# A change to a kernel

A Trainium2 kernel in raw Bass. Each change is traced through the code before it is run; then its result is given, and at the end why.

## The inputs

From the reference program:

~~~python
D_MODEL = 1024
BATCH = 1
SEQ = 512
DEPTH = 1
CHUNK = 64
N_MEM = 256
A_HEADS = 8
A_HEAD_DIM = 64
A_WIDTH = A_HEADS * A_HEAD_DIM
DECAY_LORA = 64
AAA_LORA = 64
GATE_LORA = 128
LNX_EPS = 64e-5
B_BLOCKS = 8
B_WIDTH = 512
B_BLOCK_DIM = B_WIDTH // B_BLOCKS
B_CONV = 4
LRU_C = 8.0
X_HEADS = 4
X_HEAD_DIM = D_MODEL // X_HEADS
D_FF = 2816
FFN_CONV = 3
NORM_EPS = 1e-6
RWKV_COLS = 3 * A_WIDTH + DECAY_LORA + AAA_LORA + GATE_LORA
P_IN = RWKV_COLS + 2 * B_WIDTH + 2 * D_MODEL
DEPTH_2 = 2
DEEPNORM_ALPHA = (2 * DEPTH_2) ** 0.25
DEEPNORM_BETA = (8 * DEPTH_2) ** -0.25
LN_EPS = 1e-5
RMS_EPS = 1e-6
NUM_BUCKETS = 32
REL_MAX_DIST = 2048
REL_HEADS = 4
GDN_HEADS = 6
GDN_DK = 128
GDN_DV = 128
GDN_CONV = 4
GDN_CHUNK = 64
GDN_QK = GDN_HEADS * GDN_DK
GDN_V = GDN_HEADS * GDN_DV
SWA_CONFIGS = ((128, 1), (512, 4), (2048, 16))
SWA_GROUPS = len(SWA_CONFIGS)
SWA_HEADS = 4
SWA_HEAD_DIM = 64
SWA_BLOCK = 128
SWA_QKV = SWA_GROUPS * SWA_HEADS * SWA_HEAD_DIM
DIFF_HEADS = 4
def setup_inputs(seed=0):
    out = dict(first_inputs(seed))
    for name, value in second_inputs(seed + 1).items():
        if name != "x":
            out[name + "_2"] = value
    return out
def setup_inputs(seed=0):
    import zlib
    import numpy as np
    out = dict(_drawn_inputs(seed))
    spreads = {}
    factors = {'k_k': 8.0,
     'k_a': 2.711,
     'lnx_g': 3.281,
     'lnx_b': 8.0,
     'conv_b_b': 3.028,
     'b_rg_a': 8.0,
     'b_rg_x': 8.0,
     'norm_x_g': 8.0,
     'norm_mem_g': 6.599,
     'ffn_conv_b': 4.787,
     'rel_bias_2': 4.539,
     'gdn_norm_w_2': 5.49,
     'diff_lambda_2': 8.0,
     'diff_norm_w_2': 6.988,
     'gla_w_gate_2': 3.25,
     'gla_b_gate_2': 8.0,
     'gla_norm_w_2': 7.445,
     'ffn_conv_b_2': 6.484}
    for name, (base, spread) in spreads.items():
        noise = np.random.default_rng([zlib.crc32(name.encode()), seed]).standard_normal(out[name].shape)
        drawn = base * np.exp(spread * noise) if base else spread * noise
        out[name] = jnp.asarray(drawn.astype(out[name].dtype))
    for name, factor in factors.items():
        out[name] = (out[name] * factor).astype(out[name].dtype)
    return out
~~~

## The kernel

This version passes the check below. Parts that the changes do not touch are left out, as marked.

~~~python
from contextlib import ExitStack, contextmanager
import math
import numpy as np
import concourse.bass as bass
from concourse import mybir
F32 = mybir.dt.float32
F32R = mybir.dt.float32r
ALU = mybir.AluOpType
ACT = mybir.ActivationFunctionType
AX_X = mybir.AxisListType.X
P = 128
S, D = 512, 1024
NT, ND = S // P, D // P
NMEM = 256
A_HEADS, A_DIM, A_WIDTH = 8, 64, 512
NA = A_WIDTH // P
# ... lines 17 to 21 left out
RWKV_BLOCKS = (3 * A_WIDTH + 64 + 64 + 128) // P
# ... lines 23 to 32 left out
RAW, SPLIT, CHUNK = 3, 4, 8 * P
# ... lines 34 to 52 left out
    which = np.concatenate(parts)
    pad = -len(which) % 512
    which = np.concatenate([which, np.full(pad, 32)])
    return (which[None, :] == np.arange(33)[:, None]).astype(np.float32), [int(a) for a in at]
class Steps:
    def __init__(self, eng, sem):
        self.eng, self.sem, self.n = eng, sem, 0
# ... lines 60 to 62 left out
    def wait(self):
        self.eng.wait_ge(self.sem, self.n)
# ... lines 65 to 97 left out
class Weights:
    def __init__(self, nc, mem, plan, A):
        self.nc = nc
        self.raw = [mem(f"w_raw{i}", P, CHUNK) for i in range(RAW)]
        self.high = [mem(f"w_high{i}", P, CHUNK, dtype=F32R) for i in range(SPLIT)]
        self.low = [mem(f"w_low{i}", P, CHUNK, dtype=F32R) for i in range(SPLIT)]
        self.landed = [nc.alloc_semaphore(f"w_landed{i}") for i in range(RAW)]
        self.used, self.high_done, self.low_done = (nc.alloc_semaphore(f"w_{n}") for n in ("used", "high", "low"))
        self.free = [nc.alloc_semaphore(f"bank_free{i}") for i in range(BANKS)]
        self.source, self.order, self.after, self.unit, self.groups = [], {}, {}, {}, {}
        self.begin, self.finish, self.whole, self.arrived = {}, {}, {}, [0] * RAW
        self.units = self.loads = self.highs = self.lows = 0
        for run in plan:
# ... lines 111 to 119 left out
            elif len(run) > 2:
                for g, (first, blocks, tiles) in enumerate(run[1]):
                    self.rows(A, name, g, first, blocks, tiles)
# ... lines 123 to 134 left out
        self.after[name, n] = len(self.source)
# ... lines 136 to 138 left out
    def rows(self, A, name, g, first, blocks, tiles):
        kc = 8 // blocks
        for part in range(blocks):
            self.order[name, g, part] = len(self.source)
            self.source.append([A[name][n, :, part * kc:(part + 1) * kc, :] for n in range(first, first + blocks)])
        self.after[name, g] = len(self.source)
# ... lines 145 to 149 left out
    def load(self, sp, end):
        while self.loads < min(len(self.source), end):
            c = self.loads
            if c >= RAW:
                sp.wait_ge(self.low_done, c - RAW + 1)
            at = 0
            for src in self.source[c]:
                w = src.shape[1] * P
                sp.dma_start(self.raw[c % RAW][:, at:at + w].rearrange("p (k f) -> p k f", f=P), src).then_inc(
                    self.landed[c % RAW], 16)
                at += w
            self.arrived[c % RAW] += 16 * len(self.source[c])
            self.whole[c] = self.arrived[c % RAW]
            self.loads += 1
    def split_high(self, act, end):
        while self.highs < min(len(self.source), end):
            c = self.highs
            act.wait_ge(self.landed[c % RAW], self.whole[c])
            if c >= SPLIT:
                act.wait_ge(self.used, c - SPLIT + 1)
            w = self.words(c)
# ... lines 171 to 182 stand in the diff
    def first(self, name):
        return self.begin[name]
    def end(self, name):
        return self.finish[name]
    def ahead(self, name, n):
        return self.after[name, n] + SPLIT
    def wait(self, eng, name, n):
        eng.wait_ge(self.used, self.after[name, n])
# ... lines 191 to 194 left out
    def evacuated(self, eng, *key):
        u = self.unit[key]
        eng.wait_ge(self.free[u % BANKS], u // BANKS + 1)
    def emptied(self, eng, name, blocks):
        for n in range(max(0, blocks - BANKS), blocks):
            self.evacuated(eng, name, n)
# ... lines 201 to 204 left out
    def sums(self, pe, PS, name, group, high, low, ready=None):
# ... lines 206 to 211 left out
        first = 8 * group[0][1]
        for j in range(min(8, depth - first)):
            k = first + j
            if ready is not None:
                pe.wait_ge(ready, k + 1)
            for n, part in group:
# ... lines 218 to 220 left out
                wh, wl = (w[c % SPLIT][:, j * P:(j + 1) * P] for w in (self.high, self.low))
# ... lines 222 to 225 left out
                if j == min(8, depth - first) - 1:
                    last.then_inc(self.used, 1)
    def sums_rows(self, pe, PS, name, g, tokens, high, low):
        nc = self.nc
        first, blocks, tiles = self.groups[name][g]
        kc = 8 // blocks
        for t in range(tiles):
            self.take(pe, name, g, t)
        for part in range(blocks):
            c = self.order[name, g, part]
            pe.wait_ge(self.low_done, c + 1)
            for j in range(kc):
                k = part * kc + j
                wh, wl = (w[c % SPLIT][:].rearrange("p (n k f) -> p n k f", f=P, k=kc)[:, :, j, :]
                          for w in (self.high, self.low))
                for t in range(tiles):
                    out = self.bank(PS, name, g, t)[:, 0:blocks * P]
# ... lines 243 to 248 left out
        self.nc, self.x, self.gain, self.high, self.low = nc, x, gain, high, low
        self.S = {n: R[prefix + n] for n in FOLD}
# ... lines 251 to 262 left out
    def pool(self, pool, k):
        pool.wait_ge(self.S["sq_ok"], k + 1)
        if k == 0:
            self.nc.gpsimd.tensor_copy(self.acc[:], self.sq[0][:]).then_inc(self.S["acc_ok"], 1)
        else:
            pool.wait_ge(self.S["acc_ok"], k)
            self.nc.gpsimd.tensor_tensor(self.acc[:], self.acc[:], self.sq[k % 2][:], ALU.add).then_inc(
                self.S["acc_ok"], 1)
# ... lines 271 to 285 left out
        self.nc, self.x, self.ready, self.gain, self.bias, self.high, self.low = nc, x, ready, gain, bias, high, low
        self.S = {n: R[prefix + n] for n in LN}
# ... lines 288 to 316 left out
    def pool(self, pool, k):
        gp = self.nc.gpsimd
        pool.wait_ge(self.S["zc_ok"], k + 1)
        if k == 0:
            gp.tensor_copy(self.sum[:], self.x[:, 0, :]).then_inc(self.S["sum_ok"], 1)
            pool.wait_ge(self.S["sq_ok"], 1)
            gp.tensor_copy(self.squares[:], self.sq[0][:]).then_inc(self.S["squares_ok"], 1)
        else:
            pool.wait_ge(self.S["sum_ok"], k)
            gp.tensor_tensor(self.sum[:], self.sum[:], self.x[:, k, :], ALU.add).then_inc(self.S["sum_ok"], 1)
            pool.wait_ge(self.S["sq_ok"], k + 1)
            pool.wait_ge(self.S["squares_ok"], k)
            gp.tensor_tensor(self.squares[:], self.squares[:], self.sq[k % 2][:], ALU.add).then_inc(
                self.S["squares_ok"], 1)
# ... lines 331 to 395 left out
def split_low(nc, dve, src, high, low, k, high_done, done):
    dve.wait_ge(high_done, k + 1)
    nc.vector.tensor_tensor(low[:, k, :], src[:, k, :], high[:, k, :].bitcast(F32), ALU.subtract).then_inc(done, 1)
def trios(blocks):
    return [[(n, 0) for n in blocks[0:3]]] + [[(n, 0)] for n in blocks[3:]]
# ... lines 401 to 449 left out
def unit_lower_inverse(nc, C, PS, MT, TT, T, BT, W1, heads):
    groups = [(0, heads // 2), (heads // 2, heads)]
    with stage(nc, "first", "masked", "bt_sums", "bt_ready", "t_sums", "tt_ready") as (
            block, first, masked, bt_sums, bt_ready, t_sums, tt_ready):
        G = len(groups)
        @block.gpsimd
        def _(pool):
            for level in range(1, LEVELS):
                for g, (a, b) in enumerate(groups):
# ... lines 459 to 464 left out
        def _(pe):
            for g, (a, b) in enumerate(groups):
                pe.wait_ge(first, 2 * g + 2)
# ... lines 468 to 470 left out
            for level in range(1, LEVELS):
                for g, (a, b) in enumerate(groups):
# ... lines 473 to 481 left out
                for g, (a, b) in enumerate(groups):
# ... lines 483 to 490 left out
        def _(act):
            for level in range(LEVELS):
                for g, (a, b) in enumerate(groups):
# ... lines 494 to 499 left out
        def _(dve):
            for g, (a, b) in enumerate(groups):
                n = b - a
                nc.vector.tensor_tensor(TT[:, a:b, :], MT[:, a:b, :],
                                        C["level_mask"][:, 0:1, :].broadcast_to([P, n, P]), ALU.mult).then_inc(first, 1)
                dve.wait_ge(first, 2 * g + 1)
                nc.vector.tensor_tensor(TT[:, a:b, :], TT[:, a:b, :],
                                        C["ident"][:, None, :].broadcast_to([P, n, P]), ALU.add).then_inc(first, 1)
# ... lines 508 to 510 left out
            for level in range(1, LEVELS):
                for g, (a, b) in enumerate(groups):
# ... lines 513 to 519 left out
def attention(nc, C, PS, items, width, values):
    with stage(nc, "scores_ready", "logits_ready", "max_ready", "exp_ready", "probs_ready", "turned", "turned_sb",
# ... lines 522 to 567 left out
        def _(dve):
# ... lines 569 to 585 left out
            for t in range(N + 1):
                if t < N:
# ... lines 588 to 591 left out
                    for i, (c, w, bank, pc, bias) in enumerate(it["logits"]):
# ... lines 593 to 603 left out
                    for i, (a, b) in enumerate(it["softmaxes"]):
# ... lines 605 to 612 left out
        def _(act):
            for t in range(N + 2):
                if t < N:
                    it, par = items[t], t % 2
                    act.wait_ge(max_ready, t + 1)
                    for i, (a, b) in enumerate(it["softmaxes"]):
# ... lines 619 to 652 left out
def project(nc, W, PS, name, src, evac):
    who, emit = evac
    blocks, width = len(W.groups[name]), src.shape[2]
    with stage(nc, "high_ok", "low_ok", "own") as (block, high_ok, low_ok, own), Memory(nc) as mem:
        high, low = [mem(n, P, src.shape[1], width, dtype=F32R) for n in ("act_high", "act_low")]
        @block.sync
        def _(sp):
            W.load(sp, W.end(name) + SPLIT + RAW)
# ... lines 661 to 664 left out
        def read(eng, n, steps):
            W.wait(eng, name, n)
            W.freed(emit(n, W.bank(PS, name, n)[:, 0:width], steps), name, n)
        @block.scalar
        def _(act):
            steps = Steps(act, own)
            W.split_high(act, W.first(name) + SPLIT)
            for k in range(src.shape[1]):
                split_high(nc, act, src, high, k, high_ok)
            for n in range(blocks):
                W.split_high(act, W.ahead(name, n))
                if who == "scalar":
                    read(act, n, steps)
            if who == "scalar":
                W.emptied(act, name, blocks)
# ... lines 680 to 690 stand in the diff
                W.emptied(dve, name, blocks)
def project_rows(nc, W, PS, name, src, dst):
    with stage(nc, "high_ok", "low_ok") as (block, high_ok, low_ok), Memory(nc) as mem:
        high, low = [mem(n, P, ND, src.shape[2], dtype=F32R) for n in ("act_high", "act_low")]
        @block.sync
        def _(sp):
            W.load(sp, W.end(name) + SPLIT + RAW)
# ... lines 698 to 703 left out
        def _(act):
            W.split_high(act, W.first(name) + SPLIT)
            for k in range(ND):
                split_high(nc, act, src, high, k, high_ok)
            for g, (first, blocks, tiles) in enumerate(W.groups[name]):
                W.split_high(act, W.ahead(name, g))
                W.wait(act, name, g)
                for t in range(tiles):
                    W.freed(nc.scalar.activation(
                        dst[:, first:first + blocks, t, :],
                        W.bank(PS, name, g, t)[:, 0:blocks * P].rearrange("p (n f) -> p n f", f=P), ACT.Copy),
                        name, g, t)
# ... lines 716 to 726 stand in the diff
    ld, cu, kn, bv = LD[:, :, t], CU[:, :, t], KN[:, :, t], BV[:, :, t]
    with Memory(nc) as mem:
        R0, A0 = mem("r_start", P, NA, P), mem("a_start", P, NA, P)
# ... lines 730 to 733 left out
        with stage(nc, "exponent", "expd", "own_v", "own_a") as (block, exponent, expd, own_v, own_a), \
# ... lines 735 to 737 left out
            end = CU[:, :, n * P + P - 1:n * P + P].broadcast_to([P, NA, P])
            @block.vector
            def _(dve):
# ... lines 741 to 743 left out
                steps(nc.vector.tensor_tensor(X[3][:], end, cu, ALU.subtract))
# ... lines 745 to 770 left out
        with stage(nc, "scored", "kept", "turned", "rows_ready") as (block, scored, kept, turned, rows_ready):
            @block.tensor
            def _(pe):
                for i, (left, right, _, _) in enumerate(pairs):
# ... lines 775 to 783 left out
                for i, src in enumerate((v, KE, BE)):
# ... lines 785 to 788 left out
            def _(act):
                for i, dst in enumerate((VT, KET, BET)):
# ... lines 791 to 794 left out
            def _(dve):
                for i, (_, _, dst, mask) in enumerate(pairs):
# ... lines 797 to 931 left out
def gdn_chunk(nc, C, PS, QKV, BETA, GAM, ST, O, n):
# ... lines 933 to 936 left out
    with Memory(nc) as mem:
# ... lines 938 to 941 left out
        with stage(nc, "spread", "act_done", "dve_done", "own_v", "own_a") as (
# ... lines 943 to 952 left out
            def _(act):
                steps = Steps(act, own_a)
                act.wait_ge(spread, 1)
                for g, (a, b) in enumerate(groups):
# ... lines 957 to 966 left out
            def _(dve):
# ... lines 968 to 971 left out
                for g, (a, b) in enumerate(groups):
# ... lines 973 to 986 left out
        with stage(nc, "scored", "own_v") as (block, scored, own_v):
# ... lines 988 to 996 left out
            def _(dve):
                steps = Steps(dve, own_v)
                dve.wait_ge(scored, 1)
                for g, (a, b) in enumerate(groups):
# ... lines 1001 to 1010 left out
                steps.one(nc.vector.tensor_tensor(MT[:], MT[:], C["before"][:, None, :].broadcast_to([P, H, P]), ALU.mult))
# ... lines 1012 to 1014 left out
        with stage(nc, "sums", "read", "state") as (block, sums, read, state), Memory(nc) as mem2:
# ... lines 1016 to 1034 left out
            def _(act):
                act.wait_ge(sums, 2)
                for g, (a, b) in enumerate(groups):
# ... lines 1038 to 1041 left out
                for g, (a, b) in enumerate(groups):
# ... lines 1043 to 1047 left out
            def _(dve):
                dve.wait_ge(sums, 1)
                for g, (a, b) in enumerate(groups):
# ... lines 1051 to 1260 left out
MIX_ORDER = [14, 18, 15, 19, 16, 20, 17, 21, 12, 13, 4, 5, 6, 7, 0, 1, 2, 3, 8, 9, 10, 11]
def mixer_region(nc, C, W, PS, A, E, x, constants, scratch, bias_row, rows_stored, gate_b, keep):
    M, KN, BV, YB, SG = (keep[n] for n in ("M", "KN", "BV", "YB", "SG"))
    LD, CU = x[:, 0:NA, :], x[:, NA:2 * NA, :]
    high, low = (E.at(n, kb, P, ND, S, dtype=F32R) for n, kb in (("x_high", 104), ("x_low", 120)))
    sq, acc, rstd = [E.at("sq", kb, P, S) for kb in (68, 70)], E.at("acc", 72, P, S), E.at("rstd", 74, P, S)
    raw = [E.at("raw", kb, P, S) for kb in (76, 78, 80)]
# ... lines 1268 to 1279 left out
    blocks = [("mix_in", n) for n in MIX_ORDER] + [("mix_gate_a", n) for n in range(ND)] + [
        ("mix_gate_b", n) for n in range(ND)]
    mixing = [i for i, (name, n) in enumerate(blocks) if name == "mix_in" and n < RWKV_BLOCKS]
    with region(nc, "gain", *(f"x{k}" for k in range(ND)), "constants", "filled", "raw_read", "conved", "gates", "ga",
                "tanh", "decay", "den", "twice", "root", "u", "ux", "one", "scan", "yb", "mixed", "wide", "lora", "gated",
                "kn", "squared", "head_sums", "k_norm", "kn_done", "own", "rest", "score", "rows", "row_out", "tables", *(f"b_out{b}" for b in range(4)),
                "lam_act", "lam_dve", *FOLD) as (block, R):
        fold = Fold(nc, R, "", x, C["norm_mix_g"], high, low, sq, acc, rstd, PS[6][:])
        @block.sync
        def _(sp):
# ... lines 1290 to 1294 left out
            W.load(sp, RAW)
# ... lines 1296 to 1299 left out
            W.load(sp, W.end("mix_gate_b") + SPLIT + RAW)
# ... lines 1301 to 1304 left out
        def _(pe):
# ... lines 1306 to 1313 left out
            fold.pe(pe, C)
            W.sums(pe, PS, "mix_in", W.groups["mix_in"][1], high, low)
            for i in range(4, len(blocks)):
                name, n = blocks[i]
                W.sums(pe, PS, name, [(n, 0)], high, low)
                if i in (5, 7, 9, 11):
                    k = (i - 5) // 2
                    pe.wait_ge(R["conved"], k + 1)
# ... lines 1322 to 1348 left out
        def _(act):
# ... lines 1350 to 1356 left out
            for k in range(ND):
                act.wait_ge(R[f"x{k}"], 16)
                fold.act(act, k)
# ... lines 1360 to 1362 left out
            fold.act_rstd(act, C)
            for i, (name, n) in enumerate(blocks):
                W.split_high(act, W.ahead(name, n))
                W.evacuated(act, name, n)
                p = raw[i % 3]
# ... lines 1368 to 1413 left out
                if i == 10:
                    act.wait_ge(R["mixed"], 1)
# ... lines 1416 to 1440 left out
                if i in (19, 20, 22, 23):
                    j = (19, 20, 22, 23).index(i)
# ... lines 1443 to 1452 left out
            act.wait_ge(R["raw_read"], len(blocks))
        @block.vector
        def _(dve):
            steps = Steps(dve, R["own"])
            nc.vector.memset(C["rms_eps"][:], RMS_EPS)
# ... lines 1458 to 1465 stand in the diff
                dve.wait_ge(R["raw_read"], i + 1)
                nc.vector.tensor_tensor(M[:, n, 0:1], M[:, n, 0:1], minus_b_mu[:, n:n + 1], ALU.add)
                nc.vector.scalar_tensor_tensor(M[:, n, 1:], p[:, 0:S - 1], C["mu"][:, n:n + 1], M[:, n, 1:], ALU.mult,
                                               ALU.add).then_inc(R["mixed"], 1)
            def conv(k):
                dve.wait_ge(R["raw_read"], 2 * k + 1)
                causal_conv(nc, steps, xb[:, k, :], raw[2 * k % 3][:], C["conv_b_w"][:, k, :], C["conv_b_b"][:, k:k + 1],
                            S).then_inc(R["conved"], 1)
# ... lines 1474 to 1511 left out
            def rest(j):
# ... lines 1513 to 1519 left out
                steps(nc.vector.tensor_tensor_scan(CU[:, j, :], C["restart"][:], LD[:, j, :], 0.0, ALU.mult, ALU.add))
                steps(nc.vector.scalar_tensor_tensor(k, scaled[:], 1.0, k, ALU.add, ALU.mult))
# ... lines 1522 to 1531 stand in the diff
                if i in (1, 3, 5, 7):
                    if i == 1:
# ... lines 1534 to 1537 left out
                if i in (9, 10, 13, 14):
                    twice((9, 10, 13, 14).index(i))
                if i in (12, 13, 16, 17):
                    scan((12, 13, 16, 17).index(i))
                if 12 <= i < 12 + NA:
# ... lines 1543 to 1545 left out
                    dve.wait_ge(R["mixed"], 3 + j)
# ... lines 1547 to 1549 left out
                    unit(i - 24)
                if 28 <= i < 28 + NA:
                    rest(i - 28)
# ... lines 1553 to 1560 stand in the diff
            def scale_input(k):
                pool.wait_ge(R["root"], k + 1)
                nc.gpsimd.memset(t[:, k, 0:1], 1.0).then_inc(R["one"], 1)
                pool.wait_ge(R["one"], k + 1)
                pool.wait_ge(R["u"], k + 1)
                nc.gpsimd.tensor_tensor(xb[:, k, :], xb[:, k, :], t[:, k, :], ALU.mult).then_inc(R["ux"], 1)
            def gate_output(k):
# ... lines 1568 to 1584 stand in the diff
    long = scratch.shape[2]
    near, far = [], []
    for h in range(SWA_HEADS):
# ... lines 1588 to 1593 left out
def residual_region(nc, C, W, PS, A, x, o, keep):
    high_o, low_o = (A.at(n, kb, P, ND, S, dtype=F32R) for n, kb in (("o_high", 72), ("o_low", 88)))
    high, low = (A.at(n, kb, P, ND, S, dtype=F32R) for n, kb in (("x_high", 104), ("x_low", 120)))
    FH, FL = (A.at(n, kb, P, NF, S, dtype=F32R) for n, kb in (("f_high", 16), ("f_low", 60)))
    g = [A.at("gate", kb, P, S) for kb in (0, 2)]
    val, raw = A.at("val", 4, P, S), A.at("raw", 6, P, S)
# ... lines 1600 to 1606 left out
    with region(nc, "o_high", "o_low", "gate_ready", "conved", "silu", "squared", "summed", "sum_read", "head_ln",
# ... lines 1608 to 1612 left out
        def _(sp):
            W.load(sp, W.end("swa_v") + SPLIT + RAW)
        @block.tensor
        def _(pe):
            for group in W.groups["co"]:
                W.sums(pe, PS, "co", group, high_o, low_o, R["o_low"])
            W.sums(pe, PS, "ffn_in", W.groups["ffn_in"][0], high, low, R["low_ok"])
            ffn_norm.pe(pe, C)
            for group in W.groups["ffn_in"][1:]:
                W.sums(pe, PS, "ffn_in", group, high, low)
            for group in W.groups["ffn_out"]:
                W.sums(pe, PS, "ffn_out", group, FH, FL, R["f_low"])
            W.sums(pe, PS, "gdn_in", W.groups["gdn_in"][0], high, low, R["last_low_ok"])
            last_norm.pe(pe, C)
            for i, group in enumerate(W.groups["gdn_in"][1:]):
                W.sums(pe, PS, "gdn_in", group, high, low)
# ... lines 1629 to 1643 left out
            for group in W.groups["swa_qk"]:
                W.sums(pe, PS, "swa_qk", group, high, low)
# ... lines 1646 to 1652 left out
            W.sums_rows(pe, PS, "swa_v", 0, lambda t, k, j: t[:, k, chunk(j)], high, low)
            W.sums_rows(pe, PS, "swa_v", 1, lambda t, k, j: t[:, k, :].rearrange(
                "p (i r) -> p r i", r=SWA_DIL)[:, j, :], high, low)
        @block.scalar
        def _(act):
            W.split_high(act, W.first("co") + SPLIT)
            for k in range(ND):
                split_high(nc, act, o, high_o, k, R["o_high"])
            for n in range(ND):
                W.split_high(act, W.ahead("co", n))
                W.evacuated(act, "co", n)
                ffn_norm.act(act, n)
            W.split_high(act, W.ahead("ffn_in", 0))
            ffn_norm.act_rstd(act, C)
            for i in range(NF):
                W.split_high(act, W.ahead("ffn_in", 2 * i))
                act.wait_ge(R["gate_ready"], i + 1)
                nc.scalar.activation(g[i % 2][:], g[i % 2][:], ACT.Gelu_apprx_tanh).then_inc(R["act_ready"], 1)
                W.split_high(act, W.ahead("ffn_in", 2 * i + 1))
                act.wait_ge(R["product"], i + 1)
                nc.scalar.activation(FH[:, i, :], g[i % 2][:], ACT.Copy).then_inc(R["f_high"], 1)
            for n in range(ND):
                W.split_high(act, W.ahead("ffn_out", n))
                W.evacuated(act, "ffn_out", n)
                last_norm.act(act, n)
            W.split_high(act, W.ahead("gdn_in", 0))
# ... lines 1679 to 1691 left out
            for n in range(24):
                W.split_high(act, W.ahead("gdn_in", n))
# ... lines 1694 to 1697 left out
                if n < 3 * GDN_HEADS:
                    act.wait_ge(R["conved"], n + 1)
                    nc.scalar.activation(QKVZ[:, n, :], buf[n % 2][:], ACT.Silu).then_inc(R["silu"], 1)
                else:
                    W.evacuated(act, "gdn_in", n)
# ... lines 1703 to 1712 left out
            W.split_high(act, W.ahead("swa_qk", 0))
# ... lines 1714 to 1722 left out
            W.split_high(act, W.ahead("swa_qk", 1))
            act.wait_ge(R["gate_dve"], 1)
            nc.scalar.activation(e[:], e[:], ACT.Ln).then_inc(R["gate_act"], 1)
            for n in range(2, 12):
                W.split_high(act, W.ahead("swa_qk", n))
# ... lines 1728 to 1734 left out
            for gr, (first, blocks, tiles) in enumerate(W.groups["swa_v"]):
                W.split_high(act, W.ahead("swa_v", gr))
                W.wait(act, "swa_v", gr)
                if gr:
                    for dst, src in keep["biases"][1]:
                        act.dma_start(dst, src).then_inc(R["biases"], 16)
                for t in range(tiles):
                    c = t if gr == 0 else NT + t
                    W.freed(nc.scalar.activation(
                        vs[:, first:first + blocks, t, :],
                        W.bank(PS, "swa_v", gr, t)[:, 0:blocks * P].rearrange("p (n f) -> p n f", f=P), ACT.Copy,
                        scale=keep["cols"][:, c:c + 1]), "swa_v", gr, t)
            for t in range(NT):
                W.evacuated(act, "swa_v", 1, t)
            act.wait_ge(R["biases"], 16 * 3 * SWA_HEADS)
# ... lines 1750 to 1760 stand in the diff
                dve.wait_ge(R["f_high"], i + 1)
                nc.vector.tensor_tensor(FL[:, i, :], g[i % 2][:], FH[:, i, :].bitcast(F32),
                                        ALU.subtract).then_inc(R["f_low"], 1)
            for n in range(ND):
                add_to_x("co", n)
# ... lines 1766 to 1775 stand in the diff
                W.evacuated(dve, "ffn_in", 2 * i)
                if i >= 2:
# ... lines 1778 to 1784 stand in the diff
                W.freed(nc.vector.tensor_tensor(val[:], W.bank(PS, "ffn_in", 2 * i + 1)[:], rstd[:], ALU.mult),
                        "ffn_in", 2 * i + 1)
                W.evacuated(dve, "ffn_in", 2 * i + 1)
                dve.wait_ge(R["act_ready"], i + 1)
                nc.vector.tensor_tensor(g[i % 2][:], g[i % 2][:], val[:], ALU.mult).then_inc(R["product"], 1)
            product_low(NF - 1)
            for n in range(ND):
                add_to_x("ffn_out", n)
# ... lines 1793 to 1802 stand in the diff
                dve.wait_ge(R["head_rstd"], b // GDN_HEADS + 1)
                nc.vector.scalar_tensor_tensor(QKVZ[:, b, :], QKVZ[:, b, :], P ** -0.5 if b < GDN_HEADS else 1.0,
                                               rs[:, b % GDN_HEADS, :], ALU.mult, ALU.mult).then_inc(
                    R["head_scaled"], 1)
            for n in range(24):
                if n < 3 * GDN_HEADS:
                    scaled_to(raw[:], "gdn_in", n)
                    W.evacuated(dve, "gdn_in", n)
                    if n >= 2:
                        dve.wait_ge(R["silu"], n - 1)
                    causal_conv(nc, steps, buf[n % 2][:], raw[:], C["gdn_conv"][:, n, :], None, S).then_inc(
                        R["conved"], 1)
                else:
                    scaled_to(QKVZ[:, n, :], "gdn_in", n)
                if n in (10, 11, 12, 18, 19, 20):
                    b = 2 * (n - 10) if n < 13 else GDN_HEADS + 2 * (n - 18)
# ... lines 1819 to 1825 stand in the diff
            nc.vector.tensor_tensor(z[:], PS[7][0:GDN_HEADS, :], rstd2[0:GDN_HEADS, :], ALU.mult).then_inc(
                R["gates_scaled"], 1)
            dve.wait_ge(R["gate_act"], 3)
            nc.vector.tensor_scalar(e[:], e[:], 1.0, None, ALU.add).then_inc(R["gate_dve"], 1)
            scaled_to(qk[:, 0, :], "swa_qk", 0)
            nc.vector.tensor_scalar(z[:], z[:], 0.0, None, ALU.max).then_inc(R["gate_dve"], 1)
            scaled_to(qk[:, 1, :], "swa_qk", 1)
# ... lines 1833 to 1840 left out
            for n in range(2, 12):
                scaled_to(qk[:, n, :], "swa_qk", n)
                if n < 2 + ND:
                    k = n - 2
# ... lines 1845 to 1851 stand in the diff
        def _(pool):
            for k in range(ND - 1):
# ... lines 1854 to 1856 left out
def layer_region(nc, C, W, PS, A, x, O, layer, odd=None, out=None):
    mixed, ffn_in, ffn_out = ("even_out", "odd_out")[layer], f"ffn_in_{layer}", f"ffn_out_{layer}"
    high_o, low_o = (A.at(n, kb, P, 8, S, dtype=F32R) for n, kb in (("o_high", 72), ("o_low", 88)))
    high, low = (A.at(n, kb, P, ND, S, dtype=F32R) for n, kb in (("x_high", 104), ("x_low", 120)))
# ... lines 1861 to 1863 left out
    with region(nc, "o_high", "o_low", "act_ready", "product", "f_high", "f_low", "own", "biases", "gd",
                "stored", *(f"a_{n}" for n in LN), *(f"b_{n}" for n in LN)) as (block, R):
        norm_a, norm_b = (
            LayerNorm(nc, R, prefix, x, lambda eng, k, name=name: W.evacuated(eng, name, k), C["ln_g"][:, i, :],
                      C["minus_g"][:, i, :], C["ln_b"][:, i, :], high, low, A, PS)
            for prefix, name, i in (("a_", mixed, 2 * layer), ("b_", ffn_out, 2 * layer + 1)))
        @block.sync
        def _(sp):
            W.load(sp, (W.end("gla_v") if odd else W.end(ffn_out)) + SPLIT + RAW)
# ... lines 1873 to 1878 left out
        def _(pe):
# ... lines 1880 to 1882 left out
            for i, group in enumerate(W.groups[mixed]):
                W.sums(pe, PS, mixed, group, high_o, low_o, R["o_low"] if i == 0 else None)
# ... lines 1885 to 1887 left out
            stream(ffn_in, 0, 1, R["a_low_ok"])
            stream(ffn_in, 1, None)
            for i, group in enumerate(W.groups[ffn_out]):
# ... lines 1891 to 1894 left out
            if odd:
                stream("diff_qk", 0, 1, R["b_low_ok"])
                stream("diff_qk", 1, None)
                W.sums_rows(pe, PS, "diff_v", 0, lambda t, k, j: t[:, k, chunk(j)], high, low)
                stream("gla_qkr", 0, None)
                W.sums_rows(pe, PS, "gla_v", 0, lambda t, k, j: t[:, k, chunk(j)], high, low)
# ... lines 1901 to 1907 left out
        def _(act):
            W.split_high(act, W.first(mixed) + SPLIT)
            for k in range(8):
                split_high(nc, act, O, high_o, k, R["o_high"])
            def norm_in(norm, name):
                for n in range(ND):
                    W.split_high(act, W.ahead(name, n))
# ... lines 1915 to 1917 left out
            norm_in(norm_a, mixed)
            for k in range(ND):
                norm_a.act_high(act, k)
            for i in range(NF):
                W.split_high(act, W.ahead(ffn_in, 2 * i))
                W.evacuated(act, ffn_in, 2 * i)
                nc.scalar.activation(g[i % 2][:], g[i % 2][:], ACT.Silu).then_inc(R["act_ready"], 1)
                W.split_high(act, W.ahead(ffn_in, 2 * i + 1))
# ... lines 1926 to 1934 left out
            for n in range(8):
                W.split_high(act, W.ahead("diff_qk", n))
                W.wait(act, "diff_qk", n)
                W.freed(nc.scalar.activation(odd["qk"][:, n, :], W.bank(PS, "diff_qk", n)[:], ACT.Copy), "diff_qk", n)
            def rows(name, dst):
                W.split_high(act, W.ahead(name, 0))
# ... lines 1941 to 1944 left out
            rows("diff_v", odd["vd"])
            for n in range(8):
                W.split_high(act, W.ahead("gla_qkr", n))
                W.wait(act, "gla_qkr", n)
                W.freed(nc.scalar.activation(odd["QKR"][:, n, :], W.bank(PS, "gla_qkr", n)[:], ACT.Copy,
                                             scale=64 ** -0.5 if n < 2 else 1.0), "gla_qkr", n)
            rows("gla_v", odd["vg"])
# ... lines 1952 to 1954 left out
            for t in range(NT):
                W.evacuated(act, "gla_v", 0, t)
            act.wait_ge(R["biases"], 16 * SWA_HEADS)
# ... lines 1958 to 1969 stand in the diff
                    W.freed(nc.vector.scalar_tensor_tensor(x[:, n, :], x[:, n, :], ALPHA, W.bank(PS, name, n)[:],
                                                           ALU.mult, ALU.add), name, n)
# ... lines 1972 to 1981 left out
            def product_low(i):
                dve.wait_ge(R["f_high"], i + 1)
                nc.vector.tensor_tensor(FL[:, i, :], g[i % 2][:], FH[:, i, :].bitcast(F32),
# ... lines 1985 to 1997 stand in the diff
                W.freed(causal_conv(nc, steps, val[:], W.bank(PS, ffn_in, 2 * i + 1)[:], taps[:, NF + i, :],
                                    bias[:, NF + i:NF + i + 1], S), ffn_in, 2 * i + 1)
                W.evacuated(dve, ffn_in, 2 * i + 1)
                dve.wait_ge(R["act_ready"], i + 1)
                nc.vector.tensor_tensor(g[i % 2][:], g[i % 2][:], val[:], ALU.mult).then_inc(R["product"], 1)
            product_low(NF - 1)
# ... lines 2004 to 2014 stand in the diff
            def norm_in(norm, final):
                norm.pool_half(pool)
# ... lines 2017 to 2023 left out
ONE = lambda blocks: [[(n, 0)] for n in range(blocks)]
PROJECTIONS = [
    ("mix_in", trios(MIX_ORDER)), ("mix_gate_a", ONE(8)), ("mix_gate_b", ONE(8)), ("branch_a", ONE(8)), ("branch_b", ONE(8)),
    ("mix_out", ONE(8)), ("cq", ONE(8)), ("ck", ONE(8)), ("cv", [(0, 4, 2), (4, 4, 2)], "rows"),
    ("co", trios(range(8))), ("ffn_in", trios(range(2 * NF))), ("ffn_out", deep_blocks()),
    ("gdn_in", trios(range(24))), ("swa_qk", ONE(12)), ("swa_v", [(0, 2, NT), (2, 4, NT)], "rows"),
    ("even_out", trios(range(8))), ("ffn_in_0", trios(range(2 * NF))), ("ffn_out_0", deep_blocks()),
    ("diff_qk", trios(range(8))), ("diff_v", [(0, 4, NT)], "rows"), ("gla_qkr", ONE(8)),
    ("gla_v", [(0, 4, NT)], "rows"),
# ... lines 2033 to 2073 left out
def build(nc, A, out, scratch):
    with Memory(nc) as keep, ExitStack() as banks:
        PS = [banks.enter_context(nc.psum_tensor(f"bank{i}", [P, 512], F32)) for i in range(8)]
        W = Weights(nc, keep, PROJECTIONS, A)
# ... lines 2078 to 2087 left out
        E = Arena(nc)
# ... lines 2089 to 2091 left out
        first = {"M": E.at("mixed", 0, P, RWKV_BLOCKS, S), "KN": E.at("kn", 28, P, NA, S), "BV": E.at("bv", 36, P, NA, S),
                 "YB": E.at("y_b", 44, P, NB, S), "SG": E.at("gate_a", 52, P, ND, S)}
        mixer_region(nc, C, W, PS, A, E, x, constants, scratch, bias_row, rows_stored, gate_b, first)
# ... lines 2095 to 2102 left out
        M, KN, BV, YB, SG = (first[n] for n in ("M", "KN", "BV", "YB", "SG"))
        LD, CU = x[:, 0:NA, :], x[:, NA:2 * NA, :]
# ... lines 2105 to 2126 left out
        with E.above(64), Memory(nc) as mem:
# ... lines 2128 to 2132 left out
            raw = o[:, :, 0:NMEM]
            load(nc, [(raw, A["mem"])])
            normalise(nc, C, PS, raw, mm, C["norm_mem_g"], width=NMEM)
# ... lines 2136 to 2150 left out
        qk, vs, QKVZ = E.at("swa_qk", 68, P, 12, S), E.at("swa_v", 92, P, 6, NT, P), E.at("qkvz", 16, P, 24, S)
# ... lines 2152 to 2189 left out
        qk, vd = E.at("diff_qk", 16, P, 8, S), E.at("diff_v", 32, P, 4, NT, P)
        QKR, vg, GD = E.at("gla_qkr", 40, P, 8, S), E.at("gla_v", 56, P, 4, NT, P), E.at("g_d", 64, 16, S)
        layer_region(nc, C, W, PS, E, x, OE, 0, odd={
            "qk": qk, "vd": vd, "QKR": QKR, "vg": vg, "GD": GD, "biases": far})
# ... lines 2194 to 2209 left out
        with E.above(82), Memory(nc) as m2:
            CU, ST = m2("cu", P, 2, S), m2("state", P, 2, P)
# ... lines 2212 to 2219 left out
        layer_region(nc, C, W, PS, E, x, OD, 1, out=out)
# ... lines 2221 to 2258 left out
def kernel(**inputs):
    import concourse.bacc as _bacc
    from concourse.bass_utils import run_bass_kernel_spmd as _run
    I = {k: np.asarray(v) for k, v in inputs.items()}
# ... lines 2263 to 2266 left out
    a.update({
# ... lines 2268 to 2272 left out
        "cv": tiled(I["w_ckv"][0][:, D:]), "co": tiled(I["w_co"][0]),
        "ffn_in": tiled(paired(I["w_ffn_in"][0])), "ffn_out": tiled(I["w_ffn_out"][0]),
        "swa_qk": tiled(even[:, 3072 + g:3072 + g + 1536]), "swa_v": tiled(even[:, 3072 + g + 1536:]),
        "gdn_in": tiled(even[:, 0:3072]), "w_ba": rows_of(even[:, 3072:3072 + g]),
        "even_out": tiled(I["w_out_even_2"][0]),
        "diff_qk": tiled(odd[:, 0:1024]), "diff_v": tiled(odd[:, 1024:1536]),
        "gla_qkr": tiled(np.concatenate([odd[:, 1536:2048], odd[:, 2560:3072]], axis=1)),
        "gla_v": tiled(odd[:, 2048:2560]), "w_gd": rows_of(odd[:, 3072:]), "odd_out": tiled(I["w_out_odd_2"][0]),
# ... lines 2281 to 2304 left out
    for name, v in a.items():
        arrays[f"in_{name}_dram"] = np.ascontiguousarray(v)
        A[name] = nc.dram_tensor(f"in_{name}_dram", v.shape, F32, kind="ExternalInput").ap()
# ... lines 2308 to 2313 left out
~~~

## The check

Each version is built for the chip and then run in the instruction-level simulator with its race detector on. The run must end, and the outputs must be finite and agree with the reference within bounds. A version can fail by a data race, a semaphore race, a deadlock, NaN or inf, wrong values, a read of memory that it has not written, or a refusal by the build. The simulator fills memory that was never written with NaN and refuses most reads of bytes that still belong to an earlier tile. The race detector takes semaphore waits and drains, with what follows from them, as order. Queue order serves between TensorE's matmuls and transposes, except in the row-tile case below; on another engine it does not order a compute instruction's write after an earlier compute instruction's read, whatever the distance. It also counts as data races, when nothing orders them, two engines on one PSUM bank and 32-partition quadrant, reads included; two matmuls from different row tiles of one tiling mode into one bank and quadrant; and two Pool instructions in which different Q7 cores both read or both write the same 16 partitions, the cores being counted from each operand's start partition. A wait on an engine's compute instruction covers its earlier compute instructions. Most reads of SBUF or PSUM bytes last written under another tensor's name are refused, padding included.

## Change 1, to the kernel above

~~~diff
--- before.py
+++ after.py
@@ -171,12 +171,12 @@
             self.nc.scalar.activation(self.high[c % SPLIT][:, 0:w], self.raw[c % RAW][:, 0:w],
                                       ACT.Copy).then_inc(self.high_done, 1)
             self.highs += 1
-    def split_low(self, dve, end):
+    def split_low(self, eng, end, on):
         while self.lows < min(len(self.source), end):
             c = self.lows
-            dve.wait_ge(self.high_done, c + 1)
+            eng.wait_ge(self.high_done, c + 1)
             w = self.words(c)
-            self.nc.vector.tensor_tensor(self.low[c % SPLIT][:, 0:w], self.raw[c % RAW][:, 0:w],
+            on.tensor_tensor(self.low[c % SPLIT][:, 0:w], self.raw[c % RAW][:, 0:w],
                                          self.high[c % SPLIT][:, 0:w].bitcast(F32),
                                          ALU.subtract).then_inc(self.low_done, 1)
             self.lows += 1
@@ -680,11 +680,11 @@
         @block.vector
         def _(dve):
             steps = Steps(dve, own)
-            W.split_low(dve, W.first(name) + SPLIT)
+            W.split_low(dve, W.first(name) + SPLIT, nc.vector)
             for k in range(src.shape[1]):
                 split_low(nc, dve, src, high, low, k, high_ok, low_ok)
             for n in range(blocks):
-                W.split_low(dve, W.ahead(name, n))
+                W.split_low(dve, W.ahead(name, n), nc.vector)
                 if who == "vector":
                     read(dve, n, steps)
             if who == "vector":
@@ -716,11 +716,11 @@
                     W.evacuated(act, name, g, t)
         @block.vector
         def _(dve):
-            W.split_low(dve, W.first(name) + SPLIT)
+            W.split_low(dve, W.first(name) + SPLIT, nc.vector)
             for k in range(ND):
                 split_low(nc, dve, src, high, low, k, high_ok, low_ok)
             for g in range(len(W.groups[name])):
-                W.split_low(dve, W.ahead(name, g))
+                W.split_low(dve, W.ahead(name, g), nc.vector)
 def rwkv_chunk(nc, C, PS, M, LD, CU, KN, BV, ST, Y, n):
     t = chunk(n)
     r, k, v = (M[:, 4 * i:4 * i + 4, t] for i in range(3))
@@ -1458,8 +1458,6 @@
             nc.vector.memset(table[32:33, :], MASKED).then_inc(R["filled"], 1)
             for k in range(ND):
                 fold.dve(dve, k)
-                if k % 2:
-                    W.split_low(dve, k // 2 + 1)
             dve.wait_ge(R["rstd_ok"], 2)
             def mix(i):
                 n, p = blocks[i][1], raw[i % 3]
@@ -1522,10 +1520,13 @@
                 dve.wait_ge(R["kn_done"], j + 1)
                 nc.vector.tensor_tensor(BV[:, j, :], BV[:, j, :], KN[:, j, :], ALU.mult).then_inc(R["rest"], 1)
             for i, (name, n) in enumerate(blocks):
-                W.split_low(dve, W.ahead(name, n))
                 W.wait(dve, name, n)
                 if i >= 3:
                     dve.wait_ge(R["raw_read"], i - 2)
+                if i in (3, 5, 7, 9):
+                    dve.wait_ge(R["conved"], (i - 1) // 2)
+                if i - 3 in mixing:
+                    dve.wait_ge(R["mixed"], mixing.index(i - 3) + 1)
                 W.freed(nc.vector.tensor_tensor(raw[i % 3][:], W.bank(PS, name, n)[:], rstd[:], ALU.mult), name, n)
                 if i - 1 in mixing:
                     mix(i - 1)
@@ -1553,8 +1554,11 @@
             dve.wait_ge(R["rest"], NA)
         @block.gpsimd
         def _(pool):
-            for k in range(ND - 1):
-                fold.pool(pool, k)
+            for k in range(ND):
+                if k < ND - 1:
+                    fold.pool(pool, k)
+                if k % 2:
+                    W.split_low(pool, k // 2 + 1, nc.gpsimd)
             def gate_input(k):
                 pool.wait_ge(R["ga"], 2 * k + 2)
                 nc.gpsimd.tensor_tensor(xb[:, k, :], xb[:, k, :], gx[:, k, :], ALU.mult).then_inc(R["u"], 1)
@@ -1568,17 +1572,16 @@
                 pool.wait_ge(R["scan"], k + 1)
                 pool.wait_ge(R["raw_read"], 2 * k + 2)
                 nc.gpsimd.tensor_tensor(YB[:, k, :], YB[:, k, :], t[:, k, :], ALU.mult).then_inc(R["yb"], 1)
-            for k in range(3):
-                gate_input(k)
-            scale_input(0)
-            scale_input(1)
-            gate_input(3)
-            gate_output(0)
-            gate_output(1)
-            scale_input(2)
-            scale_input(3)
-            gate_output(2)
-            gate_output(3)
+            for i, (name, n) in enumerate(blocks):
+                W.split_low(pool, W.ahead(name, n), nc.gpsimd)
+                if i in (7, 9, 11, 13):
+                    gate_input((i - 7) // 2)
+                if i in (12, 16):
+                    scale_input((i - 12) // 2)
+                    scale_input((i - 12) // 2 + 1)
+                if i in (14, 18):
+                    gate_output((i - 14) // 2)
+                    gate_output((i - 14) // 2 + 1)
             pool.wait_ge(R["yb"], NB)
 def bias_cuts(scratch, G0, G12, TZ):
     _, at = one_hot_positions()
@@ -1750,11 +1753,11 @@
         @block.vector
         def _(dve):
             steps = Steps(dve, R["own"])
-            W.split_low(dve, W.first("co") + SPLIT)
+            W.split_low(dve, W.first("co") + SPLIT, nc.vector)
             for k in range(ND):
                 split_low(nc, dve, o, high_o, low_o, k, R["o_high"], R["o_low"])
             def add_to_x(name, n):
-                W.split_low(dve, W.ahead(name, n))
+                W.split_low(dve, W.ahead(name, n), nc.vector)
                 W.wait(dve, name, n)
                 W.freed(nc.vector.tensor_tensor(x[:, n, :], x[:, n, :], W.bank(PS, name, n)[:], ALU.add), name, n)
             def product_low(i):
@@ -1766,10 +1769,10 @@
                 if n:
                     ffn_norm.dve(dve, n - 1)
             ffn_norm.dve(dve, ND - 1)
-            W.split_low(dve, W.ahead("ffn_in", 0))
+            W.split_low(dve, W.ahead("ffn_in", 0), nc.vector)
             dve.wait_ge(R["rstd_ok"], 2)
             for i in range(NF):
-                W.split_low(dve, W.ahead("ffn_in", 2 * i))
+                W.split_low(dve, W.ahead("ffn_in", 2 * i), nc.vector)
                 W.wait(dve, "ffn_in", 2 * i)
                 W.freed(nc.vector.tensor_tensor(raw[:], W.bank(PS, "ffn_in", 2 * i)[:], rstd[:], ALU.mult),
                         "ffn_in", 2 * i)
@@ -1778,7 +1781,7 @@
                     dve.wait_ge(R["f_low"], i - 1)
                 causal_conv(nc, steps, g[i % 2][:], raw[:], taps[:, i, :], bias[:, i:i + 1],
                             S).then_inc(R["gate_ready"], 1)
-                W.split_low(dve, W.ahead("ffn_in", 2 * i + 1))
+                W.split_low(dve, W.ahead("ffn_in", 2 * i + 1), nc.vector)
                 if i:
                     product_low(i - 1)
                 W.wait(dve, "ffn_in", 2 * i + 1)
@@ -1793,10 +1796,10 @@
                 if n:
                     last_norm.dve(dve, n - 1)
             last_norm.dve(dve, ND - 1)
-            W.split_low(dve, W.ahead("gdn_in", 0))
+            W.split_low(dve, W.ahead("gdn_in", 0), nc.vector)
             dve.wait_ge(R["last_rstd_ok"], 2)
             def scaled_to(t, name, n):
-                W.split_low(dve, W.ahead(name, n))
+                W.split_low(dve, W.ahead(name, n), nc.vector)
                 W.wait(dve, name, n)
                 W.freed(nc.vector.tensor_tensor(t, W.bank(PS, name, n)[:], rstd2[:], ALU.mult), name, n)
             def scale_head(b):
@@ -1819,7 +1822,7 @@
                     scale_head(b)
                     scale_head(b + 1)
             dve.wait_ge(R["last_sq_ok"], ND)
-            W.split_low(dve, W.ahead("swa_qk", 0))
+            W.split_low(dve, W.ahead("swa_qk", 0), nc.vector)
             dve.wait_ge(R["gates"], 1)
             nc.vector.tensor_tensor(BETA[:], PS[6][0:GDN_HEADS, :], rstd2[0:GDN_HEADS, :], ALU.mult).then_inc(
                 R["gates_scaled"], 1)
@@ -1845,7 +1848,7 @@
                     nc.vector.scalar_tensor_tensor(x[:, k, :], x[:, k, :], C["norm_final_g"][:, k:k + 1], rstd2[:],
                                                    ALU.mult, ALU.mult).then_inc(R["final"], 1)
             for gr in range(2):
-                W.split_low(dve, W.ahead("swa_v", gr))
+                W.split_low(dve, W.ahead("swa_v", gr), nc.vector)
             dve.wait_ge(R["final"], ND)
             W.emptied(dve, "swa_qk", 12)
         @block.gpsimd
@@ -1958,12 +1961,12 @@
         @block.vector
         def _(dve):
             steps = Steps(dve, R["own"])
-            W.split_low(dve, W.first(mixed) + SPLIT)
+            W.split_low(dve, W.first(mixed) + SPLIT, nc.vector)
             for k in range(8):
                 split_low(nc, dve, O, high_o, low_o, k, R["o_high"], R["o_low"])
             def norm_in(norm, name):
                 for n in range(ND):
-                    W.split_low(dve, W.ahead(name, n))
+                    W.split_low(dve, W.ahead(name, n), nc.vector)
                     W.wait(dve, name, n)
                     if name == ffn_out:
                         dve.wait_ge(R["a_x_final"], n + 1)
@@ -1985,13 +1988,13 @@
                                         ALU.subtract).then_inc(R["f_low"], 1)
             norm_in(norm_a, mixed)
             for i in range(NF):
-                W.split_low(dve, W.ahead(ffn_in, 2 * i))
+                W.split_low(dve, W.ahead(ffn_in, 2 * i), nc.vector)
                 W.wait(dve, ffn_in, 2 * i)
                 if i >= 2:
                     dve.wait_ge(R["f_low"], i - 1)
                 W.freed(causal_conv(nc, steps, g[i % 2][:], W.bank(PS, ffn_in, 2 * i)[:], taps[:, i, :],
                                     bias[:, i:i + 1], S), ffn_in, 2 * i)
-                W.split_low(dve, W.ahead(ffn_in, 2 * i + 1))
+                W.split_low(dve, W.ahead(ffn_in, 2 * i + 1), nc.vector)
                 if i:
                     product_low(i - 1)
                 W.wait(dve, ffn_in, 2 * i + 1)
@@ -2004,11 +2007,11 @@
             norm_in(norm_b, ffn_out)
             if odd:
                 for n in range(8):
-                    W.split_low(dve, W.ahead("diff_qk", n))
-                W.split_low(dve, W.ahead("diff_v", 0))
+                    W.split_low(dve, W.ahead("diff_qk", n), nc.vector)
+                W.split_low(dve, W.ahead("diff_v", 0), nc.vector)
                 for n in range(8):
-                    W.split_low(dve, W.ahead("gla_qkr", n))
-                W.split_low(dve, W.ahead("gla_v", 0))
+                    W.split_low(dve, W.ahead("gla_qkr", n), nc.vector)
+                W.split_low(dve, W.ahead("gla_v", 0), nc.vector)
                 dve.wait_ge(R["b_x_final"], ND)
         @block.gpsimd
         def _(pool):
~~~

### Trace

1. The diff in order.
   - `Weights.split_low` takes an engine `eng` for waiting and `on` for issuing. It touches `low`, `raw`, `high`, `high_done` and `low_done`.
   - `project`, `project_rows`, `residual_region` and `layer_region` pass `nc.vector`, so their instructions and waits are as before.
   - `mixer_region` vector: the split in the fold loop goes.
   - `mixer_region` vector: the split at the head of the block loop goes, and waits on `conved` (i = 3, 5, 7, 9) and `mixed` (i-3 in `mixing`) come in.
   - `mixer_region` gpsimd: the fold loop runs 8 trips with the splits of chunks 0..3. The block loop does the remaining splits, with the gate calls placed at fixed i.

2. Operand legality. Pool now runs `tensor_tensor(low, raw, high.bitcast(F32), ALU.subtract)` on [128, w], w at most 1024. All three are SBUF tiles of `mem`, with no PSUM operand. All start at partition 0, so core k serves the same 16 partitions each time. The Trainium skill's GPSIMD page lists elementwise `tensor_tensor` as ordinary work computed in fp32, so the subtraction keeps its value. The output dtype F32R is the one DVE wrote. No printed rule refuses it on Pool, but nothing printed shows an F32R output there before; a small residue stays.

3. Slots. Does a Pool write of `low[c % 4]` overtake the matmul that reads chunk c-4? Pool waits `high_done >= c+1`. Act issued that high after `act.wait_ge(self.used, c - SPLIT + 1)`, and `used` rises on the last matmul of c-4. For c = 4, `used >= 1` stands between. Does Act overwrite `high[c % 4]` while Pool reads c-4? The same `used` count comes from PE, which waited `low_done >= c-3`, raised by Pool after its read. Does sync overwrite `raw[c % 3]`? It waits `low_done >= c-2`, which is Pool's read of c-3. All three close.

4. `low_done` with two incrementing engines. In the mixer only Pool increments it; later only DVE does. The last mixer trip is `W.ahead("mix_gate_b", 7)`, so Pool's last count is `W.end("mix_gate_b")+4`. Pool's closing `wait_ge(R["yb"], NB)` does not itself cover those last splits. Sync does: its last load is c = end+4+3-1, which waits `low_done >= end+4`. That count is met only when every Pool split is complete, and it stands before sync leaves the region. The following stages start after the block closes. Moreover, the next DVE split waits for a high whose load comes after that count. The semaphore handover is ordered.

5. Fold loop order. Pool runs fold 0, fold 1, split chunk 0 (`high_done >= 1`), fold 2, fold 3, split 1, fold 4, fold 5, split 2, fold 6, split 3. At k = 7 there is no fold, as before. Can the splits starve the fold? A Pool stop at chunk 0 comes after `acc_ok` has reached 2, so a two-slot `sq` user for squares 2 and 3 can proceed. Act's fold loop and its unseen tail (1360 to 1362) place the highs; the removed DVE splits had the same places after `k = 1, 3, 5, 7`. Chunk 3 needs `raw[0]`, whose load waits `low_done >= 1`, done at k = 1. No cycle is visible.

6. Block loop progress. With one chunk per block, `ahead` at i is about i+5, so Pool has finished chunk i+4 before its gate call at i. At i = 7, `low_done` reaches 12. Pool then waits `ga >= 2`; PE supplies the gate matmul after block 5, needing `low_done` about 6 and `conved` 1. Act may advance until a high needs a load beyond the finished splits, about iteration 10. The exact Act line is left out, but three iterations of slack exist.

7. Middle trips. Old gate order: inputs 0,1,2, scales 0,1, input 3, outputs 0,1, scales 2,3, outputs 2,3. New order by i: 7, 9, 11 inputs; 12 scales 0,1; 13 input 3; 14 outputs 0,1; 16 scales 2,3; 18 outputs 2,3. Identical sequence. Does DVE's `scan(0)` at i = 12 wait for `ux` that Pool cannot issue? Pool's split at 12 needs Act's iteration 12, which needs evacuation 11 only. Act's own iteration needs evacuation 12, issued before the scan. Output 1 at Pool i = 14 needs `scan >= 2`, from DVE i = 13; PE needs `low_done` 14 there and Pool has given 19. `scan(2)` at DVE 16 needs scale 2 at Pool 16, after a split that needs DVE's evacuation 15. At i = 18, `scan(3)` comes from DVE 17, with about 23 chunks split. After that the loop only splits. No circular wait on the printed lines.

8. What the removed DVE split waits carried. Formerly `high_done >= i+5` told DVE that Act had passed evacuation i-1, so earlier DVE reads were complete before a write. Now `raw_read >= i-2` shows only what precedes evacuation i-3. Does the write of `raw[i % 3]` race with a DVE reader of block i-3?
   - i = 3: slot 0, block 0, read by `conv(0)` at i = 1; wait `conved >= 1`.
   - i = 5: slot 2, `conv(1)` at i = 3; wait 2.
   - i = 7: slot 1, `conv(2)`; wait 3.
   - i = 9: slot 0, `conv(3)`; wait 4.
   - i = 11: slot 2, block 8, read by `mix(8)` at i = 9; wait `mixed >= 1`.
   - i = 24: block 21, `mixing.index` 13, issued at i = 22; wait `mixed >= 14`.
   Other slots have Act readers covered by `raw_read`. All these counts are already issued by DVE itself, so none blocks for ever.

9. Other DVE write-after-read pairs that leaned on the old wait. Scans and gate buffers are indexed by k. `rest` uses `steps(...)` around `scaled`; its start (1513 to 1519) and the bodies of `twice` and `unit` are left out, so a shared scratch there cannot be ruled on. PE's bank reuse still waits `free` through `take`. Fold writes go to distinct `low[:, k]`, so the dropped fold waits guard nothing visible.

10. Weighing. The riskiest new access is DVE's rewrite of `raw[i % 3]` without the old indirect order; the added `conved` and `mixed` waits close it with exact counts. The Pool splits are ordered by `high_done`, `used` and `low_done`, and the gate sequence keeps its order with slack. The remaining doubt is a hidden scratch race or a hidden late `ga` or `root`. The forecast is a pass.

Verdict before the run: it passes the check (chance of passing: 76 in 100).

### Result

The version passed the check. It also gave the right result on a Trainium2 chip.

## Why change 1 passed

A near version failed with a data race:

~~~text
RaceCondition: Single-core race (core 0)
WRITE(raw_77_60) without proper synchronization with prior op READ(raw_77_60) which is DVE instruction #19, but this WRITE is only synchronized with DVE instructions through #18.
[cut]
~~~

From that version to this one:

~~~diff
--- before.py
+++ after.py
@@ -1524,4 +1524,8 @@
                 if i >= 3:
                     dve.wait_ge(R["raw_read"], i - 2)
+                if i in (3, 5, 7, 9):
+                    dve.wait_ge(R["conved"], (i - 1) // 2)
+                if i - 3 in mixing:
+                    dve.wait_ge(R["mixed"], mixing.index(i - 3) + 1)
                 W.freed(nc.vector.tensor_tensor(raw[i % 3][:], W.bank(PS, name, n)[:], rstd[:], ALU.mult), name, n)
                 if i - 1 in mixing:
~~~

The weak point is DVE's rewrite of `raw[i % 3]`, two trips after DVE itself read block i-3 in that slot. Before the change, `W.split_low(dve, W.ahead(name, n))` ordered it indirectly: it waited `high_done >= i + 5`, and Act issues that high only after `W.evacuated` for block i-1, which covers the DVE reads issued earlier. With the split on Pool, `raw_read >= i - 2` reaches back only to block i-3's own use, while `conv` and `mix` read the slot later on DVE.

The added waits restore the order. Block 3 waits `conved >= 1`, blocks 5, 7 and 9 wait for 2, 3 and 4, and blocks 11 to 24 wait `mixed >= 1` to 14. Each count was issued by DVE in an earlier trip, so none can block. The Pool splits stay ordered by `high_done`, `used` and `low_done`.

The near version lacks only these lines. Its message names a WRITE of `raw_77_60` after DVE instruction #19's READ, synchronized only through #18. The pair is likely block 3's write against `conv(0)`; the message does not name the lines. The deciding rule, from the stated check, is that queue order on DVE does not order a write after an earlier read.

The trace in hindsight. The forecast was right. Step 8 decided it: it found what the removed split had carried, and its `conved` and `mixed` counts recount correctly.

Step 4, "a high whose load comes after that count", is false: the next DVE split is of chunk end+4, whose load waits `low_done >= end+2`, not end+4. Its sync argument suffices without it.

Step 7, "needs evacuation 11 only", is false: chunk 16's high also waits `used >= 13`. No cycle follows.

Steps 5, 6 and 9 rested partly on left-out lines. The run settles their doubts for this build, and step 2's about an F32R output on Pool.

To carry over. When work with waits moves off an engine, list which of that engine's own write-after-read pairs those waits ordered indirectly, and match each reused slot with a wait on its last reader.
